# A change to a kernel

A Trainium2 kernel in raw Bass. Each change is traced through the code before it is run; then its result is given, and at the end why.

## The inputs

From the reference program:

~~~python
D_MODEL = 1024
BATCH = 1
SEQ = 256
DEPTH = 2
N_MIXERS = 2
N_POOL_GROUPS = 4
POOL_GROUP = D_MODEL // N_POOL_GROUPS
POOL_WINDOWS = (2, 4, 8, 16)
N_HEADS = 16
QK_NOPE = 64
QK_ROPE = 32
V_HEAD = 64
Q_LORA = D_MODEL // 4
KV_LORA = D_MODEL // 8
ROPE_THETA = 10000.0
D_FF = 11 * D_MODEL // 4
Q_BLOCK = 128
EPS = 1e-6
N_MOD = 9
N_POOL_LAYERS = (DEPTH + 1) // 2
N_MLA_LAYERS = DEPTH // 2
ATTN_SCALE = (QK_NOPE + QK_ROPE) ** -0.5
DEPTH_2 = 1
CONV_DIM = 512
CONV_WIDTH = 3
NSA_HEADS = 8
NSA_KV_GROUPS = 2
NSA_HPG = NSA_HEADS // NSA_KV_GROUPS
NSA_HEAD_DIM = 64
NSA_DIM = NSA_HEADS * NSA_HEAD_DIM
CMP_LEN = 32
CMP_STRIDE = 16
CMP_HIDDEN = 256
SLC_LEN = 64
SLC_TOPN = 8
SLC_FORCE_BONUS = 1e6
WINDOW = 512
NSA_QBLOCK = 64
GDN_HEADS = 4
GDN_HEAD_DIM = 128
GDN_DIM = GDN_HEADS * GDN_HEAD_DIM
GDN_CONV = 4
GDN_CHUNK = 64
N_BRANCH = 3
BRANCH_DIM = 512
D_IN = 3 * CONV_DIM + NSA_DIM + 6 * NSA_KV_GROUPS * NSA_HEAD_DIM + 3 * NSA_HEADS + 4 * GDN_DIM + 2 * GDN_HEADS
def setup_inputs(seed=0):
    out = dict(first_inputs(seed))
    for name, value in second_inputs(seed + 1).items():
        if name != "x":
            out[name + "_2"] = value
    return out
def setup_inputs(seed=0):
    import zlib
    import numpy as np
    out = dict(_drawn_inputs(seed))
    spreads = {}
    factors = {'pool_b': 3.349,
     'mla_q_norm': 4.126,
     'norm_mix_2': 5.455,
     'nsa_qk_gain_2': 57.127,
     'cmp_pe_2': 64.0,
     'gdn_a_log_2': 3.159,
     'gdn_out_gain_2': 64.0,
     'b_gate_2': 24.499,
     'norm_ffn_2': 19.041,
     'b_router_group_2': 26.766,
     'b_router_expert_2': 57.524,
     'cmp_w1_2': 3.42,
     'cmp_w2_2': 3.11}
    for name, (base, spread) in spreads.items():
        noise = np.random.default_rng([zlib.crc32(name.encode()), seed]).standard_normal(out[name].shape)
        drawn = base * np.exp(spread * noise) if base else spread * noise
        out[name] = __import__('jax').numpy.asarray(drawn.astype(out[name].dtype))
    for name, factor in factors.items():
        out[name] = (out[name] * factor).astype(out[name].dtype)
    return out
~~~

## The kernel

This version passes the check below. Parts that the changes do not touch are left out, as marked.

~~~python
from contextlib import ExitStack
import concourse.bass as bass
from concourse import mybir
F32 = mybir.dt.float32
F32R = mybir.dt.float32r
ALU = mybir.AluOpType
ACT = mybir.ActivationFunctionType
AX = mybir.AxisListType
P = 128
S = 256
D = 1024
KT = D // P
TT = S // P
SLOT = KT * P
CHUNK = 3 * SLOT
# ... lines 16 to 34 left out
BASE = {}
# ... lines 36 to 39 left out
    BASE[_n] = _at
# ... lines 41 to 52 left out
NFILL = 76
def build(nc, stream, cols_d, ident_d, x_d, masks_d, gain_d, out_d):
    ctx = ExitStack()
    with ctx:
# ... lines 57 to 59 left out
        def sem(name):
            if name not in names:
                names[name] = ctx.enter_context(nc.semaphore(name))
            return names[name]
# ... lines 64 to 82 left out
        psA = ctx.enter_context(nc.psum_tensor("psA", [P, 4, 512], F32))
        psG = ctx.enter_context(nc.psum_tensor("psG", [P, 2, 512], F32))
        psS = ctx.enter_context(nc.psum_tensor("psS", [P, 2, 512], F32))
        ident, ones, before = cst[:, 0:P], cst[:, P:2 * P], cst[:, 2 * P:3 * P]
# ... lines 87 to 96 left out
        def chunk(n, a=0, b=CHUNK):
            return ring[:, n % RING, a:b]
# ... lines 99 to 141 left out
        def band(g, t):
# ... lines 143 to 147 left out
            return chunk(BASE["pool"], at, at + b - a), a, b
        HY = part(0, 4).rearrange("p (h k s) -> p h k s", h=2, k=KT)
        WS = [part(i, 2).rearrange("p (h n) -> p h n", h=2) for i in (4, 6, 8)]
        AP = part(22).rearrange("p (b h s) -> p b h s", b=2, h=2)
        chunk_used, h_ready, x_ready = sem("chunk_used"), sem("h_ready"), sem("x_ready")
        full = [sem(f"chunk_full{j}") for j in range(RING)]
        def arrived(eng, n, i=0):
            if isinstance(i, int):
                eng.wait_ge(full[(n + i) % RING], 16 * ((n + i) // RING + 1))
            else:
                eng.wait_ge(full[n % RING], i * 16 // RING + 16 * (n // RING + 1))
        def take_over(eng, stage):
            arrived(eng, BASE[stage] - 1 + RING)
# ... lines 161 to 169 left out
        def mixed_done(eng, m, t, d):
            if t == 0:
                eng.wait_ge(sem("y_half"), m + 1)
            elif d == 0:
                eng.wait_ge(sem("y_three"), m + 1)
            elif m == 1:
                eng.wait_ge(sem("pool_turn"), 1)
            elif m == 4:
                eng.wait_ge(chunk_used, BASE["mla"] + 7)
# ... lines 179 to 187 left out
        def _(sp):
# ... lines 189 to 195 left out
            for n in range(RING, 2 * RING):
                sp.wait_ge(chunk_used, n + 1 - RING)
# ... lines 198 to 202 left out
            with sp.Fori(2, BASE["moe"] // RING) as r:
                i = r * RING
                for j in range(RING):
                    sp.wait_ge(chunk_used, i + (j + 1 - RING))
                    sp.dma_start(ring[:, j, :], stream[bass.ds(i + j, 1), :, :].rearrange("o p n -> (o p) n")).then_inc(full[j], 16)
            for n in range(whole, BASE["out"] + 2 + RING):
                sp.wait_ge(chunk_used, n + 1 - RING)
# ... lines 210 to 220 left out
            def pair(r, p, final=False):
                free = c + 8 * (p - 1) + 1
                for j in range(8):
                    if j >= n_ring or not final:
                        sp.wait_ge(chunk_used, r * 48 + (free + j))
                    if j >= n_ring:
                        late(r, p, j - n_ring)
                    elif not final:
                        in_ring(r, c + n_ring * (p + 1) + j)
            sp.wait_ge(sem("hyb_acc"), 1)
            for i in range(LATE):
                late(0, 0, i)
            sp.wait_ge(chunk_used, c)
# ... lines 234 to 239 left out
            pair(0, 15, final=True)
# ... lines 241 to 304 left out
        def merged(m, n=1):
            if m < 4:
                return blk(18)[:, m * S:(m + n) * S]
            return H[:, m - 4:m - 4 + n, :].rearrange("p t s -> p (t s)")
# ... lines 309 to 319 left out
        def chunk_ends(s):
            return s == NFILL - 1 or ((s + 1) % 3 == 2 if s <= 40 else (s - 41) % 3 == 2)
# ... lines 322 to 330 left out
        EVAC, _n = {}, {"u_dve": 0, "u_act": 0}
        for _s in range(NFILL):
            _k = kind(_s)[0]
            _e = "u_dve" if _k == "branch" or (_k == "in" and (_s in GDN_TILE or 20 <= _s < 32)) else "u_act"
            if _e == "u_dve" or _k == "gate" or _s % 2 == 1:
                _n[_e] += 1
                EVAC[_s] = _e, _n[_e]
# ... lines 338 to 364 left out
        def _(pe):
            def mm(out, lhsT, rhs, start, stop):
                return nc.tensor.matmul(out, lhsT, rhs, start=start, stop=stop, skip_group_check=True)
# ... lines 368 to 389 left out
            def first_ada(j):
                if j == 5:
                    pe.wait_ge(sem("mod_in"), 16)
                else:
                    arrived(pe, j)
                if j < 4:
                    for k in (2 * j, 2 * j + 1):
                        for i in range(3):
                            a = (3 * (k % 2) + i) * 512
                            last = row(psA[32 * i:32 * i + 32, 0, :], k, chunk(j, a, a + 512), k == 0, k == KT - 1)
                else:
                    for q, k in enumerate(range(6) if j == 4 else (6, 7)):
                        for i in range(2):
                            a, at = (2 * q + i) * S, 32 * (2 * (k % 2) + i)
                            last = row(psA[at:at + 32, 1, 0:S], k, chunk(j, a, a + S), k < 2, k >= KT - 2)
                last.then_inc(sem("mod_sum") if j == 5 else chunk_used, 1)
            def rest_ada():
                arrived(pe, 5)
                for q in range(2):
                    for i in range(4):
                        a = SLOT + (2 * i + q) * S
                        last = row(psA[32 * i:32 * i + 32, 2, 0:S], 2 * i + q, chunk(5, a, a + S), q == 0, q == 1)
                last.then_inc(chunk_used, 1)
# ... lines 413 to 457 left out
            def out_product(c, src, name):
                for k in range(KT - 2):
                    cc, a = c + k // 3, k % 3 * SLOT
                    arrived(pe, cc)
                    for t in range(TT):
                        for d in range(2):
                            last = mm(psA[:, 2 * t + d, :], src(k)[:, t * P:(t + 1) * P],
                                      chunk(cc, a + d * 512, a + d * 512 + 512), start=(k == 0), stop=False)
                    if k % 3 == 2:
                        last.then_inc(chunk_used, 1)
                arrived(pe, c + 2)
                for t in range(TT):
                    for d in range(2):
                        for k in (KT - 2, KT - 1):
                            a = k % 3 * SLOT + d * 512
                            last = mm(psA[:, 2 * t + d, :], src(k)[:, t * P:(t + 1) * P],
                                      chunk(c + 2, a, a + 512), start=False, stop=(k == KT - 1))
                        if t + d == 1:
                            last.then_inc(sem("y_three" if t else "y_half"), 1)
                last.then_inc(sem(name), 1)
            def ffn(t0, nf, layer, na=0, g0=0):
# ... lines 479 to 493 left out
                def down_bank(f, tok, d, first=False, final=False):
                    t = t0 + f
                    for g, h in ((1, 0), (0, 1), (0, 0)):
                        last = mm(psA[:, 2 * tok + d, :], AP[:, t % 2, h, tok * P:(tok + 1) * P],
                                  WD[t % 3][:, g, d * 512:(d + 1) * 512],
                                  start=(first and g == 1), stop=final and g == h == 0)
                    return last
                def down(i, f, first=False):
# ... lines 502 to 504 left out
                    for tok in range(TT):
                        for d in range(2):
                            last = down_bank(f, tok, d, first)
                    last.then_inc(sem("down_done"), 1)
                def last_downs():
# ... lines 510 to 518 left out
                    down_bank(nf - 1, 0, 0, final=True)
                    down_bank(nf - 1, 0, 1, final=True).then_inc(sem("y_half"), 1)
                    down_bank(nf - 1, 1, 0, final=True).then_inc(sem("y_three"), 1)
                    down_bank(nf - 2, 1, 1).then_inc(sem("down_done"), 1)
                    down_bank(nf - 1, 1, 1, final=True).then_inc(sem("down_done"), 1)
# ... lines 524 to 572 left out
                down(0, 0, first=True)
# ... lines 574 to 598 left out
            def pool():
                c = BASE["pool"]
                arrived(pe, c)
                def mapped(g):
                    for k in range(2):
                        pe.wait_ge(sem("h_ve" if g >= 2 else "h_ac"), 2 * (g % 2) + k + 1)
                        a = (2 * g + k) * S
                        for u in range(TT):
                            last = mm(psG[:, g % 2, u * S:(u + 1) * S], H[:, 2 * g + k, u * P:(u + 1) * P],
                                      chunk(c, a, a + S), start=(k == 0 and u == 0), stop=(k == 1))
# ... lines 609 to 617 left out
                def token_major(g, t):
# ... lines 619 to 622 left out
                    if g == 3:
                        last.then_inc(sem("pool_turn" if t else "y_half"), 1)
                    elif g == 1 and t == 1:
                        last.then_inc(sem("y_three"), 1)
# ... lines 627 to 641 left out
                pe.sem_inc(chunk_used, 1)
                token_major(3, 0)
                token_major(3, 1)
            def mla():
                c = BASE["mla"]
                take_over(pe, "mla")
                def latent(m):
                    cc, s = c + m // 3, m % 3
                    arrived(pe, cc)
                    for k in range(KT):
# ... lines 652 to 654 left out
                        last = mm(out, chunk(cc, s * SLOT + k * P, s * SLOT + k * P + P),
                                  H[:, k, :], start=(k == 0), stop=(k == KT - 1))
                    last.then_inc(sem("mla_lat"), 1)
                def query(j):
                    out = psG[:, j, :] if j < 2 else psS[:, 0, :]
                    for e in range(2):
                        h = 2 * j + e
                        cc, a = c + 2 + h // 12, (h % 12) * 256
                        arrived(pe, cc)
                        for k in range(2):
                            last = mm(out[:, e * S:(e + 1) * S], chunk(cc, a + k * P, a + k * P + P), CQN[:, k, :],
                                      start=(e == 0 and k == 0), stop=(k == 1))
                    last.then_inc(sem("mla_qps"), 1)
                def keys(b):
                    for i in range(2):
                        a = SLOT + (2 * b + i) * P
                        last = mm(psA[:, b, i * S:(i + 1) * S], chunk(c + 1, a, a + P), CQN[:, 2, :],
                                  start=(i == 0), stop=True)
                    last.then_inc(sem("mla_kv"), 1)
                def values(i):
# ... lines 675 to 678 left out
                    mm(psS[:, half_, :], CQN[:, 2, t * P:(t + 1) * P], chunk(c + 1, a, a + 512),
# ... lines 680 to 720 left out
                arrived(pe, c + 3)
                pe.wait_ge(sem("mla_sq"), 2)
                mm(psG[:, 0, 0:S], chunk(c + 3, SLOT + 1024, SLOT + 1024 + P), KR, start=True,
# ... lines 724 to 726 left out
                pe.sem_inc(chunk_used, 1)
# ... lines 728 to 744 left out
                for u in range(HEADS):
                    j = (u + 3) // 2
                    if u % 2 == 1 and j < HEADS // 2:
                        pe.wait_ge(sem("mla_kvout"), 8)
                        pe.wait_ge(sem("mla_q"), j)
                        if j in (2, 6):
                            pe.sem_inc(chunk_used, 1)
# ... lines 752 to 759 left out
                pe.sem_inc(chunk_used, 1)
                out_product(c + 4, lambda k: MO[:, k, :], "chunk_used")
            def hybrid():
# ... lines 763 to 770 left out
                def evacuated(s):
                    pe.wait_ge(sem(EVAC[s][0]), EVAC[s][1])
                def fill(s):
# ... lines 774 to 776 left out
                    if 4 <= s < 48 and s % 2 == 0:
                        evacuated(s - 3)
                        if s - 4 in EVAC:
                            evacuated(s - 4)
                    elif 48 <= s < 73:
                        evacuated(45 if s == 48 else s - 1)
                    elif s == 73:
                        pe.wait_ge(sem("branch_lo"), 9)
                    elif s >= 74:
                        evacuated(s - 2)
                    w = WS[s % 3]
# ... lines 788 to 797 left out
                    else:
                        for terms in (((1, 0), (0, 1)), ((0, 0),)):
                            for k in range(KT):
                                for g, h in terms:
                                    last = mm(psG[:, bank, a:a + S], w[:, g, k * P:(k + 1) * P], HY[:, h, k, :],
                                              start=(a == 0 and k == 0 and g == 1),
                                              stop=(g == h == 0 and k == KT - 1))
                    last.then_inc(sem("slot_done"), 1)
                    if s == 1:
                        after("gdn_act", GA, "gt")
                    if chunk_ends(s):
                        pe.sem_inc(chunk_used, 1)
# ... lines 810 to 818 left out
                arrived(pe, c)
                pe.wait_ge(sem("slot_lo"), 1)
                bank, a, n = slot_bank(0)
                def small(k):
                    pe.wait_ge(sem("h_step"), KT * NORMED[6] + (k - 3 if k >= 4 else k + 5))
                    return mm(psS[0:32, 0, 0:S], chunk(c, k * 32, k * 32 + 32), H[:, k, :],
                              start=(k == 4), stop=(k == 3))
                for k in range(KT):
                    pe.wait_ge(sem("hy_hi"), k + 1)
                    for g in (1, 0):
                        mm(psG[:, bank, a:a + S], WS[0][:, g, k * P:(k + 1) * P], HY[:, 0, k, :],
# ... lines 830 to 835 left out
                for k in range(KT):
                    pe.wait_ge(sem("hy_lo"), k + 1)
                    last = mm(psG[:, bank, a:a + S], WS[0][:, 0, k * P:(k + 1) * P], HY[:, 1, k, :],
                              start=False, stop=(k == KT - 1))
                last.then_inc(sem("slot_done"), 1)
# ... lines 841 to 952 left out
                cc = BASE["cmp"]
                after("nsa_dve", SD, "bl")
                after("gdn_act", GA, "nroot")
                for y in range(2):
                    for l in range(16):
                        s, j = y * 4 + l // 4, l % 4
                        q, a = cc + s // 3, (s % 3) * SLOT + j * S
                        if j == 0:
                            arrived(pe, q)
                        last = mm(psS[32 * j:32 * j + 32, y, 0:S], BL[y][:, l, :, :].rearrange("p g c -> p (g c)"),
                                  chunk(q, a, a + S), start=(l < 4), stop=(l >= 12))
# ... lines 964 to 986 left out
                arrived(pe, cc + 2)
                for g in range(2):
                    for k in range(2):
                        a = w2 + (k * 2 + g) * P
                        mm(psS[:, 0, g * NCMP:(g + 1) * NCMP], chunk(cc + 2, a, a + P), HID[:, 0, k, g, :],
                           start=(k == 0), stop=(k == 1))
                for g in range(2):
                    for k in range(2):
                        a = w2 + (4 + k * 2 + g) * P
                        last = mm(psS[0:NCMP, 1, g * P:(g + 1) * P], HID[:, 1, k, g, :], chunk(cc + 2, a, a + P),
# ... lines 997 to 1004 left out
                pe.sem_inc(chunk_used, 3)
# ... lines 1006 to 1063 left out
                            for j, o in enumerate((S, 0, P)):
                                last = nc.tensor.transpose(psS[:, g, j * P:(j + 1) * P],
                                                           NPB[p % 2][:, a + o:a + o + P], ident)
                    last.then_inc(sem("nsa_tr"), 1)
                def product(p):
                    t, y = PAIRS[p]
                    pe.wait_ge(sem("nsa_pt"), p + 1)
                    if p == 0:
                        evacuated(47)
                    elif y == 0:
                        pe.wait_ge(sem("branch_lo"), 5 + t)
                    src = NPTB[p % 2]
                    if y == 0:
                        for g in range(2):
                            last = mm(psG[64 * g:64 * g + 64, 1, 0:S], VGC[:, g, 64 * g:64 * g + 64],
                                      src[0:NCMP, 384 * g:384 * g + S], start=True, stop=False)
                    else:
                        for kt, (o, w) in enumerate(((0, S), (P, P))):
                            for g in range(2):
                                a = 384 * g + S * kt
                                last = mm(psG[64 * g:64 * g + 64, 1, o:S], VG[:, y - 1, kt, 64 * g:64 * g + 64],
                                          src[:, a:a + w], start=False, stop=(y == 2 and kt == 1))
                    last.then_inc(sem("nsa_pv"), 1)
                after("nsa_dve", SD, "ready")
                scores(0)
                scores(1)
                fill(47)
                for p in range(11):
                    fill(48 + 2 * p)
                    turn(p)
                    if p + 2 < 12:
                        scores(p + 2)
                    fill(49 + 2 * p)
                    product(p)
                turn(11)
                fill(70)
                product(11)
# ... lines 1101 to 1108 stand in the diff
                    pe.wait_ge(sem("h_ve" if k >= 4 else "h_ac"), 10)
                    a, r = 2 * SLOT + k * 36, 64 * (k % 2)
                    last = mm(psS[r:r + 36, 0, 0:S], chunk(c, a, a + 36), H[:, k, :], start=(k < 2), stop=(k >= KT - 2))
                last.then_inc(chunk_used, 1)
                idle(4, P)
                pe.wait_ge(sem("rt_lgx"), 1)
                pe.wait_ge(sem("rt_lgy"), 1)
                for t in range(TT):
                    out = psS[:, 0, S + t * 36:S + (t + 1) * 36]
                    last = mm(out, LGX[0:100, t * P:(t + 1) * P], FO[0:100, :], start=True, stop=True)
                last.then_inc(sem("rt_lgt"), 1)
                idle(26, P)
                pe.wait_ge(sem("rt_asg"), 1)
                mm(psS[:, 1, 0:E], before, ASG[:, 0, :], start=True, stop=True)
                mm(psS[:, 1, E:2 * E], before, ASG[:, 1, :], start=False, stop=False)
                mm(psS[:, 1, E:2 * E], ones, ASG[:, 0, :], start=False, stop=True).then_inc(sem("rt_cnt"), 1)
                idle(4, P)
                gather_half(0, 0, 0)
                pe.wait_ge(sem("rt_max1"), 1)
                nc.tensor.transpose(psS[0:1, 0, 0:P], blk(22)[:, 128:129], ident).then_inc(sem("rt_max1t"), 1)
                gather_half(0, 0, 1)
            def gather_half(r, p, b):
                if b == 0:
                    pe.wait_ge(sem("sp_sel"), r * 6 + (p + 1))
                for k in range(4 * b, 4 * b + 4):
                    for t in range(TT):
                        last = mm(psG[:, b, (k % 4) * P:(k % 4 + 1) * P], HTOK[:, t, k * P:(k + 1) * P],
                                  SEL[:, p % 2, t, :], start=(k % 4 == 0 and t == 0), stop=(t == 1))
                last.then_inc(sem("sp_ga"), 1)
            def half(c, g, a=0, n=512):
                a += (g % 6) * 512
                return chunk(c + g // 6, a, a + n)
            def pair_half(r, p, g, a=0, n=512):
                if g < 48 - 6 * LATE:
                    return half(BASE["moe"] + (8 - LATE) * p, g, a, n)
                a += (g % 6) * 512
                return blk(LATE_AT[(g - 48 + 6 * LATE) // 6], 3)[:, a:a + n]
            def half_arrived(r, p, g):
                if g < 48 - 6 * LATE:
                    arrived(pe, BASE["moe"] + (8 - LATE) * p + g // 6, r * (6 * (8 - LATE)))
                else:
                    pe.wait_ge(sem(f"late_{g // 6 - 8 + LATE}"), r * (6 * 16) + 16 * (p + 1))
            def half_used(ins):
                ins.then_inc(chunk_used, 1)
            def sparse():
# ... lines 1154 to 1197 left out
                def scatter(r, p, final=False):
                    pe.wait_ge(sem("sp_ys"), r * 12 + 2 * (p + 1))
                    first = isinstance(r, int) and p == 0
                    for t in range(TT):
                        for d in range(2):
                            for h in (1, 0):
                                last = mm(psA[:, 2 * t + d, :], SELT[:, p % 2, t * P:(t + 1) * P],
                                          YS[:, h, d * 512:(d + 1) * 512], start=(first and h == 1),
                                          stop=(final and h == 0))
                            if final:
# ... lines 1208 to 1227 left out
                scatter(0, NP - 1, final=True)
            def dense():
# ... lines 1230 to 1244 left out
                def step(r, p):
# ... lines 1246 to 1258 left out
                    pe.sem_inc(chunk_used, 5)
                    for h in range(2):
                        for f in range(FE):
                            for e in range(2):
# ... lines 1263 to 1265 left out
                                first = isinstance(r, int) and p == 0 and e == f == 0
                                for t in range(TT):
                                    last = mm(psA[:, 2 * t + h, :], HD[:, e * FE + f, t * P:(t + 1) * P],
                                              pair_half(r, p, g), start=first, stop=(e == 1 and f == FE - 1))
# ... lines 1270 to 1278 left out
                pe.wait_ge(chunk_used, BASE["moe"] + 8 * NP)
                pe.sem_inc(sem("moe_acc"), 4)
            pe.sem_inc(sem("down_done"), 1)
# ... lines 1282 to 1319 left out
        def _(ac):
# ... lines 1321 to 1324 left out
            def weight_parts(i, j, c, t, f):
                arrived(ac, c, j)
                if f >= 2:
                    ac.wait_ge(sem("down_done"), i + (t - 1))
                A(WG[f % 2][:, 0, :], chunk(c, 0, 2 * SLOT), ACT.Copy).then_inc(sem("hi_gu"), 1)
                A(WD[t % 3][:, 0, :], chunk(c, 2 * SLOT, CHUNK), ACT.Copy).then_inc(sem("hi_dn"), 1)
            def high_gate_up(layer, f=0):
                c = BASE[f"ffn{layer}"] + f
                arrived(ac, c)
                A(WG[f][:, 0, :], chunk(c, 0, 2 * SLOT), ACT.Copy).then_inc(sem("hi_gu"), 1)
            def high_down(layer, f=0):
# ... lines 1336 to 1338 left out
                A(WD[t % 3][:, 0, :], chunk(BASE[f"ffn{layer}"] + f, 2 * SLOT, CHUNK), ACT.Copy)\
                    .then_inc(sem("hi_dn"), 1)
            def high_slot(s):
                c, a = slot_at(s)
                arrived(ac, c)
                A(WS[s % 3][:, 0, :], chunk(c, a, a + SLOT), ACT.Copy).then_inc(sem("slot_hi"), 1)
            def high_first(u):
                c, a = BASE["ffn0"], u * SLOT
                arrived(ac, c)
                A(WG[0][:, 0, a:a + SLOT], chunk(c, a, a + SLOT), ACT.Copy).then_inc(sem("hi_first"), 1)
# ... lines 1349 to 1361 left out
            def first_norm():
# ... lines 1363 to 1370 left out
                ac.wait_ge(chunk_used, 4)
# ... lines 1372 to 1382 left out
                ac.sem_inc(sem("hi_gu"), 1)
# ... lines 1384 to 1386 left out
                ac.wait_ge(chunk_used, 6)
                A(ADRN, psA[:, 2, 0:S], ACT.Copy).then_inc(sem("ada_row"), 1)
            def passage(n, layer=None):
# ... lines 1390 to 1409 left out
                for k in range(KT if n not in (1, 4) else 4):
# ... lines 1411 to 1413 left out
                    if n == 6:
                        A(by_tok(HY[:, 0, k, :]), feature(k), ACT.Copy, scale=scale(k)).then_inc(sem("hy_hi"), 1)
# ... lines 1416 to 1531 left out
            def hybrid():
# ... lines 1533 to 1544 left out
                def tick(s):
                    what, r, m = kind(s)
                    ac.wait_ge(sem("slot_done"), s + 1)
                    if what == "gate" and s >= 48:
                        gate(s)
                    if s + 3 < NFILL:
                        high_slot(s + 3)
                    if s in (5, 11):
                        dst, src = UK[:, s // 3 - 1:s // 3 + 1, :], pair(s)
                        A(dst[0:64], src[0:64], ACT.Copy)
                        A(dst[64:P, :, 0:S - 1], src[64:P, :, 1:S], ACT.Copy).then_inc(sem("u_act"), 1)
                    elif s in (17, 19):
                        A(UZ[:, s - 17:s - 15, :], pair(s), ACT.Silu).then_inc(sem("u_act"), 1)
                    elif s in (33, 35):
                        A(UQ[:, s - 33:s - 31, :], pair(s), ACT.Copy).then_inc(sem("u_act"), 1)
                    elif s in (37, 39):
                        A(UKV[:, s - 37:s - 35, :], pair(s), ACT.Copy).then_inc(sem("u_act"), 1)
                    elif what == "gate" and s < 48 and s % 2 == 1:
                        gate(s - 1)
                        gate(s)
                    elif s in (24, 26, 30, 32):
                        t = (24, 26, 30, 32).index(s)
                        ac.wait_ge(sem("ya_ready"), t + 1)
                        A(BM[0][0][:, t, :], CY, ACT.Copy).then_inc(sem("branch_hi"), 1)
                def sigmoids(r, s):
                    ac.wait_ge(sem("u_act"), EVAC[s][1])
# ... lines 1571 to 1587 left out
                ac.wait_ge(*[sem("u_dve"), EVAC[3][1]])
# ... lines 1589 to 1604 left out
                ac.wait_ge(sem("u_dve"), EVAC[9][1])
# ... lines 1606 to 1613 left out
                ac.wait_ge(sem("u_dve"), EVAC[15][1])
# ... lines 1615 to 1634 left out
                ac.wait_ge(sem("u_act"), EVAC[35][1])
# ... lines 1636 to 1649 left out
                ac.wait_ge(sem("u_act"), EVAC[39][1])
# ... lines 1651 to 1667 left out
                def soft(p):
                    t, y = PAIRS[p]
                    ac.wait_ge(sem("nsa_max"), p + 1)
                    for g in range(2):
                        for i in range(TT):
                            a, w = (i * NCMP, NCMP) if y == 0 else ((0, S) if i else (S, P))
                            x = NPB[p % 2][:, 384 * g + a:384 * g + a + w]
                            last = A(x, x, ACT.Exp, bias=NM[p % 2][:, 2 * g + i:2 * g + i + 1],
                                     accum_out=SM[p % 2][:, 2 * g + i:2 * g + i + 1])
                    last.then_inc(sem("nsa_exp"), 1)
                def copy(p):
                    t, y = PAIRS[p]
                    ac.wait_ge(sem("nsa_tr"), p + 1)
                    if p >= 2:
                        ac.wait_ge(sem("nsa_pv"), p - 1)
                    rows, w = (NCMP, S) if y == 0 else (P, 384)
                    A(NPTB[p % 2][0:rows, 0:768].rearrange("p (g s) -> p g s", g=2)[:, :, 0:w],
                      psS[0:rows, 0:2, 0:w], ACT.Copy).then_inc(sem("nsa_pt"), 1)
                def outcome(t):
                    ac.wait_ge(sem("nsa_pv"), 3 * t + 3)
                    A(BM[1][0][:, t, :], psG[:, 1, 0:S], ACT.Copy).then_inc(sem("branch_hi"), 1)
                soft(0)
                tick(47)
                sigmoids(0, 47)
                for p in range(11):
                    tick(48 + 2 * p)
                    copy(p)
                    soft(p + 1)
                    tick(49 + 2 * p)
                    if 49 + 2 * p == 59:
                        sigmoids(2, 59)
                    if p % 3 == 2:
                        outcome(p // 3)
                copy(11)
                tick(70)
                outcome(3)
                nc.scalar.dma_start(blk(21), gain_d).then_inc(sem("gain_in"), 16)
# ... lines 1705 to 1710 stand in the diff
                A(ROUTE[0:1, 1000:1001], eps[0:1, 0:1], ACT.Exp)
                ac.wait_ge(sem("rt_max"), 1)
                A(EX, EX, ACT.Exp).then_inc(sem("rt_exp"), 1)
            def sparse():
                def selected(r, p):
                    ac.wait_ge(sem("sp_st"), r * 2 + (p + 1))
                    A(SELT[:, p % 2, :], psS[:, 1, 0:S], ACT.Copy)
                    for e in range(2):
                        q = slice(64 * e, 64 * e + 64)
                        last = A(GSL[q, p % 2:p % 2 + 1], psS[q, 1, S + e:S + e + 1], ACT.Copy)
                    last.then_inc(sem("sp_stout"), 1)
                def outcome(r, p, h):
                    if h == 0:
                        ac.wait_ge(sem("sp_stout"), r * 2 + (p + 1))
                    if h == 0:
                        ac.wait_ge(sem("sp_dn"), r * 2 + (p + 1))
                    else:
                        ac.wait_ge(chunk_used, r * 16 + (BASE["moe"] + 8 * (p + 1)))
                    A(YS[:, 0, h * 512:(h + 1) * 512], psG[:, h, :], ACT.Copy, scale=GSL[:, p % 2:p % 2 + 1])\
                        .then_inc(sem("sp_yh"), 1)
                def step(r, p):
                    ac.wait_ge(sem("sp_gu"), r * 2 + (p + 1))
                    A(HSIL, psS[:, 0, :], ACT.Silu).then_inc(sem("sp_si"), 1)
                    ac.wait_ge(sem("sp_ht"), r * 2 + (p + 1))
                    A(HT.rearrange("p f s -> p (f s)"), psS[:, 0, :], ACT.Copy).then_inc(sem("sp_htout"), 1)
                    if not isinstance(r, int) or p < NP - 1:
                        selected(r, p + 1)
                    outcome(r, p, 0)
                    outcome(r, p, 1)
                selected(0, 0)
                step(0, 0)
                step(0, 1)
                with ac.Fori(0, NP // 2 - 2) as r:
                    for j in range(2):
                        step(r, 2 + j)
                step(0, NP - 2)
                step(0, NP - 1)
# ... lines 1748 to 1784 left out
        def _(ve):
# ... lines 1786 to 1788 left out
            def ada(g0, c, j, g=0):
                arrived(ve, c, g * (2 * RING))
# ... lines 1791 to 1793 left out
                w = chunk(c).rearrange("p (k m n) -> p k m n", k=per, m=n)
# ... lines 1795 to 1804 left out
                ve.sem_inc(chunk_used, 1)
            def weight_parts(i, c, t, f):
                ve.wait_ge(sem("hi_gu"), i + (t + 1))
                V.tensor_tensor(WG[f % 2][:, 1, :], chunk(c, 0, 2 * SLOT), WG[f % 2][:, 0, :],
                                ALU.subtract).then_inc(sem("lo_gu"), 1)
                ve.wait_ge(sem("hi_dn"), i + (t + 1))
                V.tensor_tensor(WD[t % 3][:, 1, :], chunk(c, 2 * SLOT, CHUNK), WD[t % 3][:, 0, :],
                                ALU.subtract).then_inc(sem("lo_dn"), 1)
                ve.wait_ge(sem("lo_gu"), i + (t + 1))
                ve.wait_ge(sem("lo_dn"), i + (t + 1))
                ve.sem_inc(chunk_used, 1)
# ... lines 1816 to 1827 left out
            def mod_sums(layer, a, n, count):
# ... lines 1829 to 1833 left out
                ve.sem_inc(sem("mod_made"), 1)
# ... lines 1835 to 1839 left out
            def low_gate_up(layer, f=0):
                t = NF * layer + f
                ve.wait_ge(sem("hi_gu"), t + 1)
                V.tensor_tensor(WG[f][:, 1, :], chunk(BASE[f"ffn{layer}"] + f, 0, 2 * SLOT), WG[f][:, 0, :],
                                ALU.subtract).then_inc(sem("lo_gu"), 1)
            def low_down(layer, f=0):
                t = NF * layer + f
                ve.wait_ge(sem("hi_dn"), t + 1)
                V.tensor_tensor(WD[t % 3][:, 1, :], chunk(BASE[f"ffn{layer}"] + f, 2 * SLOT, CHUNK), WD[t % 3][:, 0, :],
                                ALU.subtract).then_inc(sem("lo_dn"), 1)
            def parts_made(layer, f=0):
                ve.wait_ge(sem("lo_gu"), NF * layer + f + 1)
                ve.wait_ge(sem("lo_dn"), NF * layer + f + 1)
                ve.sem_inc(chunk_used, 1)
            def low_slot(s):
                c, a = slot_at(s)
                ve.wait_ge(sem("slot_hi"), s + 1)
                V.tensor_tensor(WS[s % 3][:, 1, :], chunk(c, a, a + SLOT), WS[s % 3][:, 0, :],
                                ALU.subtract).then_inc(sem("slot_lo"), 1)
            def low_first():
                ve.wait_ge(sem("hi_first"), 1)
                V.tensor_tensor(WG[0][:, 1, 0:SLOT], chunk(BASE["ffn0"], 0, SLOT), WG[0][:, 0, 0:SLOT],
                                ALU.subtract).then_inc(sem("lo_first"), 1)
            def low_second():
                c = BASE["ffn0"]
                ve.wait_ge(sem("hi_gu"), 1)
                V.tensor_tensor(WG[0][:, 1, SLOT:2 * SLOT], chunk(c, SLOT, 2 * SLOT), WG[0][:, 0, SLOT:2 * SLOT],
                                ALU.subtract).then_inc(sem("lo_gu"), 1)
# ... lines 1868 to 1871 left out
                ve.wait_ge(chunk_used, 6)
# ... lines 1873 to 1908 left out
            def lows(k, hi, lo, done):
                ve.wait_ge(sem(hi[0]), hi[1] + k + 1)
                ve.wait_ge(sem("h_step"), done)
                V.tensor_tensor(lo[:, 1, k, :], H[:, k, :], lo[:, 0, k, :], ALU.subtract)\
# ... lines 1913 to 1940 left out
            def passage(n, layer=None, released=None):
# ... lines 1942 to 1948 left out
                else:
                    ve.wait_ge(sem("y_half"), 7)
                    V.tensor_tensor(both(X[:, 0, :]), both(X[:, 0, :]), psA[:, 0:2, :], ALU.add).then_inc(x_ready, 1)
                    ve.wait_ge(sem("y_three"), 7)
                    link(V.tensor_tensor(X[:, 1, 0:512], X[:, 1, 0:512], psA[:, 2, :], ALU.add))
                    ve.wait_ge(sem("hyb_acc"), 1)
# ... lines 1955 to 1971 left out
                split, pair = (("hy_hi", 0, "hy_lo"), HY) if n == 6 else (("h_hi", 8 * layer, "h_lo"), HP)
# ... lines 1973 to 1990 left out
            def ffn(c0, t0, nf, na=0, g0=0, ahead=None, sums=None):
# ... lines 1992 to 1995 left out
                def low(i, f):
                    ve.wait_ge(sem("hidden_hi"), i + (t0 + f + 1))
                    V.tensor_tensor(AP[:, f % 2, 1, :], act[:, f % 2, :], AP[:, f % 2, 0, :],
                                    ALU.subtract).then_inc(sem("act_ready"), 1)
# ... lines 2000 to 2044 left out
            def sparse():
# ... lines 2046 to 2048 left out
                def low(r, p):
                    for h in range(2):
                        ve.wait_ge(sem("sp_yh"), r * 4 + (2 * p + h + 1))
                        V.scalar_tensor_tensor(YS[:, 1, h * 512:(h + 1) * 512], psG[:, h, :], GSL[:, p % 2:p % 2 + 1],
                                               YS[:, 0, h * 512:(h + 1) * 512], ALU.mult, ALU.subtract)\
# ... lines 2054 to 2084 left out
            def pool():
# ... lines 2086 to 2089 left out
                ve.wait_ge(chunk_used, BASE["pool"] + 1)
# ... lines 2091 to 2094 left out
            def mla():
# ... lines 2096 to 2100 left out
                arrived(ve, c + 3)
                both = chunk(c + 3, SLOT, SLOT + 512)
                cos = chunk(c + 3, SLOT + 512, SLOT + 512 + S)
                sin = chunk(c + 3, SLOT + 512 + S, SLOT + 512 + 2 * S)
# ... lines 2105 to 2140 left out
            def hybrid():
# ... lines 2142 to 2150 left out
                def evac(s, ins):
                    ins.then_inc(sem("u_dve"), 1)
                    ve.wait_ge(sem("u_dve"), EVAC[s][1])
# ... lines 2154 to 2165 left out
                def conv_low(t):
                    ve.wait_ge(sem("branch_hi"), t + 1)
                    link(V.tensor_tensor(BM[0][1][:, t, :], CY, BM[0][0][:, t, :], ALU.subtract), "branch_lo")
# ... lines 2169 to 2176 left out
                def short_conv(s):
# ... lines 2178 to 2185 left out
                    else:
                        ins = V.tensor_tensor(CY, CC, x, ALU.mult)
                        evac(s, ins)
                        ve.sem_inc(sem("ya_ready"), 1)
                def merge(s):
                    what, r, b = kind(s)
                    ve.wait_ge(sem("gate_act"), {0: 0, 2: 2, 1: 4}[r] + 1 + b // 2)
                    if r == 0:
                        evac(s, V.tensor_tensor(merged(2 * b, 2), gate_tile(r, 2 * b, 2), slot_out(s), ALU.mult))
                    else:
                        t = (act, sg)[s % 2][:, :, :].rearrange("p a s -> p (a s)")
                        link(V.tensor_tensor(t, gate_tile(r, 2 * b, 2), slot_out(s), ALU.mult))
                        evac(s, V.tensor_tensor(merged(2 * b, 2), merged(2 * b, 2), t, ALU.add))
# ... lines 2199 to 2202 left out
                def tick(s):
                    ve.wait_ge(sem("slot_done"), s + 1)
                    if s in (25, 27, 31, 33):
                        conv_low((25, 27, 31, 33).index(s))
                    if s in GDN_TILE and s % 2 == 1:
                        taps(s - 1)
                        taps(s)
                    elif s in (25, 27):
                        short_conv(s - 1)
                        if s == 27:
                            short_conv(s)
                        for y in range(2):
                            transposed((s - 19) // 2, y)
                        conv_taps((s - 20) // 3)
                        if s == 25:
                            short_conv(s)
                    elif 20 <= s < 32 and s % 2 == 1:
                        short_conv(s - 1)
                        short_conv(s)
                    elif kind(s)[0] == "branch":
                        merge(s)
                    if s + 3 < NFILL:
                        low_slot(s + 3)
                def taken(s):
                    ve.wait_ge(sem("slot_done"), s + 1)
# ... lines 2228 to 2251 left out
                for u in range(NU):
                    h, n = divmod(u, 2)
                    V.scalar_tensor_tensor(DEC[:, u, :], row[:, u, :], unit_col(GC, h, n),
                                           MK[:, M_BIG:M_BIG + P], ALU.subtract, ALU.add)
                rl = RL.rearrange("p (n h) -> p h n", n=2)
                link(V.tensor_copy(rl, row[:, :, P - 1:P].rearrange("p (h n) o -> p h (n o)", n=2)))
                g_step("diff", V.tensor_tensor(GX, RL, GC, ALU.subtract))
# ... lines 2259 to 2269 left out
                ve.wait_ge(sem("u_act"), EVAC[11][1])
# ... lines 2271 to 2306 left out
                V.tensor_tensor(TM, idb, TM, ALU.subtract)
                V.tensor_tensor(TMT, idb, TMT, ALU.subtract).then_inc(sem("gdn_t"), 1)
# ... lines 2309 to 2311 left out
                for lev in range(1, 7):
# ... lines 2313 to 2316 left out
                    for y in range(2):
                        ve.wait_ge(sem("gdn_r"), 4 * lev - 3 + y)
                        V.tensor_tensor(TM[:, 4 * y:4 * y + 4, :], TM[:, 4 * y:4 * y + 4, :],
                                        psA[:, 2 + y, :].rearrange("p (u s) -> p u s", u=4),
                                        ALU.subtract).then_inc(sem("gdn_t"), 1)
# ... lines 2322 to 2331 left out
                g_step("vn", V.tensor_tensor(VNEW, UU[:, 1:NU:2, :], psA[:, 2, :].rearrange("p (h s) -> p h s", h=GH),
                                             ALU.subtract))
# ... lines 2334 to 2359 left out
                V.tensor_tensor(BM[2][1], YG, BM[2][0], ALU.subtract).then_inc(sem("branch_lo"), 1)
# ... lines 2361 to 2382 left out
                        else:
                            V.tensor_reduce(top[:, 2 * g + 1:2 * g + 2], x[:, 0:S], AX.X, ALU.max)
                            last = V.tensor_reduce(top[:, 2 * g:2 * g + 1], x[:, S:384], AX.X, ALU.max)
                    link(last)
                    link(V.tensor_scalar(NM[p % 2], top, -1.0, None, ALU.mult), "nsa_max")
                def scaled(p):
                    t, y = PAIRS[p]
                    ve.wait_ge(sem("nsa_exp"), p + 1)
                    f = FC[p % 2]
                    link(V.reciprocal(f, SM[p % 2]))
                    gate = GATE[:, :, y * 8 + t:y * 8 + t + 5:4].rearrange("p i g -> p g i")
                    f3 = f.rearrange("p (g i) -> p g i", g=2)
                    link(V.tensor_tensor(f3, f3, gate, ALU.mult))
                    for g in range(2):
                        for i in range(TT):
                            a, w = (i * NCMP, NCMP) if y == 0 else ((0, S) if i else (S, P))
                            x = NPB[p % 2][:, 384 * g + a:384 * g + a + w]
                            last = V.tensor_scalar(x, x, f[:, 2 * g + i:2 * g + i + 1], None, ALU.mult)
                    link(last, "nsa_p")
                def outcome_low(t):
                    ve.wait_ge(sem("branch_hi"), 6 + t)
                    V.tensor_tensor(BM[1][1][:, t, :], psG[:, 1, 0:S], BM[1][0][:, t, :], ALU.subtract)\
                        .then_inc(sem("branch_lo"), 1)
                largest(0)
                tick(46)
                tick(47)
                scaled(0)
                for p in range(11):
                    s = 48 + 2 * p
                    taken(s)
                    largest(p + 1)
                    low_slot(s + 3)
                    if p and p % 3 == 0:
                        outcome_low(p // 3 - 1)
                    taken(s + 1)
                    scaled(p + 1)
# ... lines 2419 to 2427 stand in the diff
                for i in range(4):
                    V.memset(ROUTE[:, 576 + i:577 + i], float(4 - i))
                V.memset(LGX[32:64], 0.0)
                link(V.tensor_tensor(FO, ident[:, 0:36], ident[:, 64:100], ALU.add))
            def router():
                w = ROUTE
                G3 = w[:, 0:64].rearrange("p (t e) -> p t e", t=2)
                LE = w[:, 128:192].rearrange("p (t e) -> p t e", t=2)
                EXL = w[:, 256:264].rearrange("p (t e) -> p t e", t=2)
                D2 = w[:, 264:266].rearrange("p (t o) -> p t o", t=2)
                OH = w[:, 336:344].rearrange("p (t e) -> p t e", t=2)
                T1 = w[:, 384:448].rearrange("p (t e) -> p t e", t=2)
                O1 = w[:, 448:512].rearrange("p (t e) -> p t e", t=2)
                O2 = w[:, 512:576].rearrange("p (t e) -> p t e", t=2)
                W4 = w[:, 576:580]
                W32 = w[:, 584:616]
                Z = w[:, 640:656].rearrange("p (i t o) -> p i t o", i=8, t=2)
                ve.wait_ge(chunk_used, BASE["out"] + 3)
                link(V.tensor_scalar(LGX[0:36], psS[0:36, 0, 0:S], col("b_rt", 0)[0:36], None, ALU.add), "rt_lgx")
                ve.wait_ge(sem("rt_lgt"), 1)
                lg = psS[:, 0, S:S + 72].rearrange("p (t c) -> p t c", t=2)
                def first_max(src, weights, out, best, n):
                    link(V.tensor_reduce(Z[:, best], src, AX.X, ALU.max))
                    link(V.tensor_tensor(out, src, Z[:, best].to_broadcast([P, 2, n]), ALU.is_equal))
                    link(V.tensor_tensor(out, out, weights[:, None, :].to_broadcast([P, 2, n]), ALU.mult))
                    link(V.tensor_reduce(Z[:, 7], out, AX.X, ALU.max))
                    link(V.tensor_tensor(out, out, Z[:, 7].to_broadcast([P, 2, n]), ALU.is_equal))
                first_max(lg[:, :, 0:4], W4, OH, 0, 4)
                link(V.tensor_scalar(OH, OH, 1.0, 1e30, ALU.subtract, ALU.mult))
                for t in range(TT):
                    last = V.tensor_tensor(LE[:, t, :].rearrange("p (g e) -> p g e", g=4),
                                           lg[:, t, 4:36].rearrange("p (g e) -> p g e", g=4),
                                           OH[:, t, :][:, :, None].to_broadcast([P, 4, 8]), ALU.add)
                link(last)
                first_max(LE, W32, O1, 1, 32)
                link(V.scalar_tensor_tensor(T1, O1, -4e30, LE, ALU.mult, ALU.add))
                first_max(T1, W32, O2, 4, 32)
                link(V.tensor_tensor(ASG, O1, O2, ALU.add), "rt_asg")
                V.tensor_tensor(EXL, lg[:, :, 0:4], Z[:, 0].to_broadcast([P, 2, 4]), ALU.subtract)
                link(V.tensor_tensor(D2, Z[:, 4], Z[:, 1], ALU.subtract), "rt_max")
# ... lines 2468 to 2493 left out
            ve.sem_inc(x_ready, 2)
# ... lines 2495 to 2507 left out
            def first_parts_made():
                ve.wait_ge(chunk_used, BASE["mla"] + 7)
# ... lines 2510 to 2559 left out
def _pack_stream(a):
# ... lines 2561 to 2577 left out
    first = np.concatenate([a["ada_w"][0][:, 12 * P:16 * P].reshape(KT, P, 4 * P).transpose(1, 0, 2).reshape(P, -1),
                            a["ada_w"][0][:, 16 * P:18 * P].reshape(KT, P, 2 * P).transpose(1, 0, 2).reshape(P, -1)], axis=1)
    out[4:6] = first.reshape(P, 2, CHUNK).transpose(1, 0, 2)
# ... lines 2581 to 2733 left out
~~~

## The check

Each version is built for the chip and then run in the instruction-level simulator with its race detector on. The run must end, and the outputs must be finite and agree with the reference within bounds. A version can fail by a data race, a semaphore race, a deadlock, NaN or inf, wrong values, a read of memory that it has not written, or a refusal by the build. The simulator fills memory that was never written with NaN and refuses most reads of bytes that still belong to an earlier tile.

## Change 1, to the kernel above

~~~diff
--- before.py
+++ after.py
@@ -1101,8 +1101,28 @@
                 fill(71)
                 for s in range(72, NFILL):
                     fill(s)
-                evacuated(NFILL - 1)
-                out_product(BASE["out"], merged, "hyb_acc")
+                def out_bank(k, t, d, first=False, final=False):
+                    for g, h in ((1, 0), (0, 1), (0, 0)):
+                        last = mm(psA[:, 2 * t + d, :], HY[:, h, k, t * P:(t + 1) * P],
+                                  WS[(k + 1) % 3][:, g, d * 512:(d + 1) * 512],
+                                  start=(first and g == 1), stop=(final and g == h == 0))
+                    return last
+                for k in range(KT - 2):
+                    pe.wait_ge(sem("mg_lo"), k // 2 + 1)
+                    pe.wait_ge(sem("wo_lo"), k + 1)
+                    for t in range(TT):
+                        for d in range(2):
+                            last = out_bank(k, t, d, first=(k == 0))
+                    last.then_inc(sem("out_k"), 1)
+                pe.wait_ge(sem("mg_lo"), 4)
+                pe.wait_ge(sem("wo_lo"), KT)
+                for t in range(TT):
+                    for d in range(2):
+                        out_bank(KT - 2, t, d)
+                        last = out_bank(KT - 1, t, d, final=True)
+                        if t + d == 1:
+                            last.then_inc(sem("y_three" if t else "y_half"), 1)
+                last.then_inc(sem("hyb_acc"), 1)
             def router():
                 c = BASE["out"] + 2
                 for k in range(KT):
@@ -1705,6 +1725,24 @@
                 tick(71)
                 sigmoids(1, 71)
                 tick(72)
+                def high_merged(b):
+                    ac.wait_ge(sem("u_dve"), EVAC[72 + b][1])
+                    A(HY[:, 0, 2 * b:2 * b + 2, :].rearrange("p k s -> p (k s)"), merged(2 * b, 2), ACT.Copy)\
+                        .then_inc(sem("mg_hi"), 1)
+                def high_out(k):
+                    if k < 3:
+                        ac.wait_ge(sem("slot_done"), 74 + k)
+                    else:
+                        ac.wait_ge(sem("out_k"), k - 2)
+                    cc, a = BASE["out"] + k // 3, k % 3 * SLOT
+                    arrived(ac, cc)
+                    A(WS[(k + 1) % 3][:, 0, :], chunk(cc, a, a + SLOT), ACT.Copy).then_inc(sem("wo_hi"), 1)
+                for b in range(4):
+                    high_merged(b)
+                    if b < 3:
+                        high_out(b)
+                for k in range(3, KT):
+                    high_out(k)
             def router():
                 ac.wait_ge(chunk_used, BASE["out"] + 3)
                 A(LGX[64:100], psS[64:100, 0, 0:S], ACT.Copy).then_inc(sem("rt_lgy"), 1)
@@ -2419,9 +2457,35 @@
                     low_slot(s + 4)
                 tick(70)
                 outcome_low(3)
-                for s in range(71, NFILL):
+                def low_merged(b):
+                    ve.wait_ge(sem("mg_hi"), b + 1)
+                    V.tensor_tensor(HY[:, 1, 2 * b:2 * b + 2, :].rearrange("p k s -> p (k s)"), merged(2 * b, 2),
+                                    HY[:, 0, 2 * b:2 * b + 2, :].rearrange("p k s -> p (k s)"), ALU.subtract)\
+                        .then_inc(sem("mg_lo"), 1)
+                def low_out(k):
+                    ve.wait_ge(sem("wo_hi"), k + 1)
+                    cc, a = BASE["out"] + k // 3, k % 3 * SLOT
+                    V.tensor_tensor(WS[(k + 1) % 3][:, 1, :], chunk(cc, a, a + SLOT), WS[(k + 1) % 3][:, 0, :],
+                                    ALU.subtract).then_inc(sem("wo_lo"), 1)
+                    if k in (2, 5):
+                        ve.wait_ge(sem("wo_lo"), k + 1)
+                        ve.sem_inc(chunk_used, 1)
+                for s in range(71, 74):
                     tick(s)
+                low_merged(0)
+                low_out(0)
+                tick(74)
+                low_merged(1)
+                low_out(1)
+                tick(75)
+                low_merged(2)
+                low_merged(3)
+                low_out(2)
+                low_out(3)
+                low_out(4)
                 orders()
+                for k in range(5, KT):
+                    low_out(k)
             def orders():
                 for i in range(32):
                     V.memset(ROUTE[:, 584 + i:585 + i], float(32 - i))
~~~

### Trace

1. Hunks in order.
 - PE: drops `evacuated(NFILL - 1)` and `out_product(BASE["out"], merged, "hyb_acc")`, and adds `out_bank`. It reads HY and WS, writes psA banks 0 to 3, waits on `mg_lo` and `wo_lo`, and increments `out_k`, `y_half`, `y_three` and `hyb_acc`.
 - ACT: `high_merged` writes HY[:,0] and increments `mg_hi`. `high_out` copies the ring's out chunks into WS[..][:,0] and increments `wo_hi`.
 - VE: `low_merged` and `low_out` write the low halves and increment `mg_lo` and `wo_lo`. `ve.sem_inc(chunk_used, 1)` runs at k = 2 and 5. `orders()` moves ahead of `low_out(5..7)`.

2. WS reuse. `fill` reads `WS[s % 3]`, so fills 73, 74 and 75 read WS[1], WS[2] and WS[0]. `high_out` writes `WS[(k + 1) % 3]`: k=0 writes WS[1] after `slot_done` 74 (fill 73 done), k=1 writes WS[2] after 75, and k=2 writes WS[0] after 76. k=3 writes WS[1] after `out_k` 1, when product 0 has finished with it. k=7 writes WS[2] after `out_k` 5, that is product 4, whose slot is 5 % 3 = 2. The low halves follow `wo_hi`, which orders them after the same events. No overwrite occurs here.

3. HY reuse. Gate fills read HY, and the last gate is s=71, since `sigmoids(1, 71)` closes it and merges 72 to 75 are the branch fills. `high_merged(0)` waits for u_dve at `EVAC[72][1]`, which follows slot_done 73. The Trainium skill states that matmuls complete in program order, so the HY reads of fills up to 71 are finished. The branch operand lines are left out; BM's high and low halves are made for them.

4. Merged data. For b=0 the writer is merge(72) on VE, whose `evac` waits on its own u_dve, and ACT waits on the same count. b=3 waits for EVAC[75]. `low_merged(b)` reads after `mg_hi` b+1. On PE, k=0 and 1 need `mg_lo` 1, k=4 and 5 need 3, and k=6 and 7 need 4. The shapes agree: two k of 256 columns make 512, as `merged(2b, 2)` does.

5. Deadlock? ACT runs merged 0, out 0, merged 1, out 1, merged 2, out 2, merged 3, then outs 3 to 7. VE runs tick 73, low_merged 0, low_out 0, tick 74, low_merged 1, low_out 1, tick 75, low_merged 2 and 3, then low_out 2, 3 and 4. `low_merged(3)` needs mg_hi 4, so ACT passes `high_out(2)`, which waits for slot_done 76. Fill 75 waits for `evacuated(73)`, which VE supplied at tick 73. `high_out(3)` needs out_k 1, which needs mg_lo 1 and wo_lo 1, both earlier on VE. The last one, `high_out(7)`, needs out_k 5, with wo_lo 5 supplied by `low_out(4)` before `orders()`. The chain always advances.

6. Product and banks. Each bank 2t+d is started once, at k=0 with g=1, and stopped at k=7 with g=h=0. Weight columns d*512 to d*512+512 lie inside a 1024-wide slot. `y_half` comes at (t,d)=(0,1), `y_three` at (1,0) and `hyb_acc` after (1,1), the same three points that `out_product` gave. A first-bank overwrite waits for mg_lo 1, behind VE's tick 73 and ACT's tick 72. Values look right, keeping three of the four split terms as the ffn does.

7. The count of `chunk_used`. Formerly PE raised it at k=2 and k=5, and the router raised it a third time; VE now makes the first two, so the total BASE["out"]+3 still holds. Chunk out is freed after `wo_lo` 3, which lies beyond ACT's and VE's reads of its three slots; chunk out+1 is freed after `wo_lo` 6. As memory reuse this is sound.

8. Order among the increments. Which increment produces which value? The preceding one is PE's in `fill(75)`: `last.then_inc(sem("slot_done"), 1)`, then, because `chunk_ends(75)` holds by `s == NFILL - 1`, `pe.sem_inc(chunk_used, 1)`. That should make the value BASE["out"]. VE's first should make BASE["out"]+1.
 VE reaches its increment through tick(75) (slot_done 76), `mg_hi` 4, `wo_hi` 3 and `wo_lo` 3. `high_out(2)` waits for slot_done 76 and for `arrived(ac, BASE["out"])`. Apart from `arrived(ac, BASE["out"])`, all of these come from fill 75's matmul, or from ACT and VE work after it; none comes from an instruction behind PE's `sem_inc`. The matmul's slot_done increment precedes nothing but its waiters, and the separate sem_inc is not before it in any wait chain.

9. Could another wait close step 8? `out_k` 1 comes after PE's sem_inc, but only `high_out(3)` waits for it, and VE increments chunk_used inside `low_out(2)`, before `low_out(3)`. `arrived` on chunk BASE["out"] means SP saw chunk_used at BASE["out"]+1-RING, an older value. The device that would give this order is `take_over(eng, stage)`, waiting on chunk BASE-1+RING, which SP loads only once chunk_used reached BASE; `mla` calls it on PE. VE also waits explicitly elsewhere: `ve.wait_ge(chunk_used, 6)` and `ve.wait_ge(chunk_used, BASE["mla"] + 7)` in `first_parts_made`. Neither kind stands before this increment.
 The waiter is real: SP's `for n in range(whole, BASE["out"] + 2 + RING)` has `sp.wait_ge(chunk_used, n + 1 - RING)`, and for n = BASE["out"]-1+RING it waits for BASE["out"], which either PE's or VE's increment can supply. The suspicion stays open and becomes the finding.

10. Remaining handovers. VE's second increment follows wo_hi 6, hence out_k 3, hence PE's sem_inc. The router's PE increment follows wo_lo 8, which VE raises after its own two. Both are ordered, so only the first is exposed. The Trainium skill's PSUM page says engines' sequencer-only instructions are distinct from engine completions, so a matmul's completion says nothing of the following sem_inc.

11. `orders()` writes ROUTE, LGX and FO while WS and HY are still in use; their addresses are left out, so nothing follows from that. Deadlock, values and tile reuse show no fault. The forecast is a semaphore race on `chunk_used`: PE's increment after fill 75 and VE's at k=2 are unordered, and SP's wait for BASE["out"] can be met by either. Data would likely come out right, so the detector is what stops it.

Verdict before the run: it fails with a semaphore race (chance of passing: 21 in 100).

### Result

The version failed with a semaphore race.

~~~text
SemaphoreRace: DVE (I-14894) increments semaphore 100:chunk_used from 173 to 174 and is not ordered after SP (I-149)'s wait for it >= 173, which can be met by PE (I-7511) (incremented it to 173) and also by this update: on hardware the wait may pass after either.
~~~

## Trying a fix

Step 8 found this fault: PE's 173 is the `sem_inc` after `fill(75)`, DVE's 174 is `low_out(2)`, and SP's wait for 173 lets either count. DVE must first wait for `BASE["out"]` in `low_out`, which orders its increment after the one that SP counts.

~~~diff
--- before.py
+++ after.py
@@ -2470,4 +2470,5 @@
                     if k in (2, 5):
                         ve.wait_ge(sem("wo_lo"), k + 1)
+                        ve.wait_ge(chunk_used, BASE["out"] + k // 3)
                         ve.sem_inc(chunk_used, 1)
                 for s in range(71, 74):
~~~

At k=2 the wait for 173 can be met only by PE's increment, so DVE's 174 follows it. At k=5 the wait for 174 is met by DVE's own earlier increment. PE's `sem_inc` needs nothing from DVE after `tick(75)`, so no deadlock and no changed total. The remaining risk is a hidden race, chiefly `orders()` writing ROUTE, LGX and FO earlier, at addresses that are left out. Chance of passing: 83 in 100.

The patched version passed the check.

The run confirms that the wait at k = 2 ends the race and causes no deadlock; the patched version was not run on a chip. The patch cures the fault. It gives up only VE's freedom to pass PE's `sem_inc`. At k = 5 the wait for 174 is met by VE's own earlier increment and adds no order. `take_over(ve, "out")` at k = 2 would likely serve too. The `orders()` risk rested on left-out addresses.

## Why change 1 failed

An increment that a wait did not count is safe when it is ordered after the wait, or after the increments that the wait counted; the message applies this rule. In the passing kernel PE made all these increments itself, in program order.

A chip would probably not be harmed (not run): if VE came first, slot_done 76 and VE's own order put the visible copies of the last fill chunk out of the ring already behind it, so SP's refill would overwrite nothing still read. Only the checker objects, on the printed lines.

The trace in hindsight. The forecast was right. Steps 8 and 9 decided it, and both hold. The recount agrees: `high_out(2)` waits for 74 + 2 = 76, `high_out(3)` for out_k 1, and SP's loop, at n = BASE["out"] - 1 + RING, for BASE["out"].

Step 3 rested on left-out lines for which fills read HY. Step 11 left the addresses of ROUTE, LGX and FO open. The patched version keeps `orders()`, the HY and WS reuse and every earlier wait, and it passed, which settles those doubts for the simulator. Step 10's clearing of the later increments agrees with that pass, since the wait at k = 5 orders nothing new.

To carry over. When a change moves an increment of a shared counting semaphore to another engine, look at each wait that it could help to meet and that should not count it. Check that the increment is ordered behind the increments which that wait counts, or behind the wait itself. To be ordered behind a matmul is not to be ordered behind a separate `sem_inc` that follows the matmul.
